# Attention value products issued once per head pair with separate odd-head weights, and interleaved half-array matmuls in the SSD step

A Trainium2 kernel in raw Bass, reviewed for correctness before it was run.

## The reference

~~~python
import math
import jax, jax.numpy as jnp
from jax import lax
import numpy as np
D_MODEL = 1024
BATCH = 1
SEQ = 512
DEPTH = 1
MIX_WIDTH = D_MODEL
SB_WIDTH = D_MODEL // 2
SB_HEADS = 8
SB_HEAD_DIM = SB_WIDTH // SB_HEADS
POOL_WIDTH = MIX_WIDTH - SB_WIDTH
POOL_WINDOWS = (2, 4, 8, 16)
POOL_GROUPS = len(POOL_WINDOWS)
POOL_GROUP_DIM = POOL_WIDTH // POOL_GROUPS
IN_WIDTH = 3 * SB_WIDTH + POOL_WIDTH
D_FF = -(-8 * D_MODEL // (3 * 256)) * 256
Q_BLOCK = 128
N_MOD = 6
EPS = 1e-6
def rmsnorm(x, g):
    xf = x.astype(jnp.float32)
    y = xf * lax.rsqrt(jnp.mean(xf * xf, axis=-1, keepdims=True) + EPS)
    return (y * g.astype(jnp.float32)).astype(x.dtype)
def stick_breaking_attention(q, k, v):
    S = q.shape[2]
    inv_sqrt = 1.0 / math.sqrt(q.shape[-1])
    outs = []
    for i in range(S // Q_BLOCK):
        L = (i + 1) * Q_BLOCK
        qb = q[:, :, i * Q_BLOCK:L].astype(jnp.float32)
        kb = k[:, :, :L].astype(jnp.float32)
        vb = v[:, :, :L].astype(jnp.float32)
        z = jnp.einsum('bhqd,bhkd->bhqk', qb, kb) * inv_sqrt
        t_idx = i * Q_BLOCK + jnp.arange(Q_BLOCK)[:, None]
        s_idx = jnp.arange(L)[None, :]
        mask = s_idx < t_idx
        log1m = jnp.where(mask, -jax.nn.softplus(z), 0.0)
        after = lax.cumsum(log1m, axis=3, reverse=True) - log1m
        logw = jax.nn.log_sigmoid(z) + after
        w = jnp.where(mask, jnp.exp(jnp.where(mask, logw, 0.0)), 0.0)
        outs.append(jnp.einsum('bhqk,bhkd->bhqd', w, vb))
    return jnp.concatenate(outs, axis=2).astype(v.dtype)
def pooling_mixer(u, w_pool, pool_scale):
    B, S, P = u.shape
    uf = u.astype(jnp.float32)
    cs = jnp.concatenate([jnp.zeros((B, 1, P), jnp.float32), jnp.cumsum(uf, axis=1)], axis=1)
    t = jnp.arange(S)
    parts = []
    for g, win in enumerate(POOL_WINDOWS):
        sl = slice(g * POOL_GROUP_DIM, (g + 1) * POOL_GROUP_DIM)
        lo = jnp.maximum(t + 1 - win, 0)
        cnt = (t + 1 - lo).astype(jnp.float32)
        csg = cs[..., sl]
        mean = (csg[:, 1:] - csg[:, lo]) / cnt[None, :, None]
        parts.append(mean - uf[..., sl])
    pooled = jnp.stack(parts, axis=2)
    y = jnp.einsum('bsgc,gcd->bsgd', pooled, w_pool.astype(jnp.float32)).reshape(B, S, P)
    return (y * pool_scale.astype(jnp.float32)).astype(u.dtype)
def first_inputs(seed: int = 0) -> dict:
    key = jax.random.key(seed)
    ks = jax.random.split(key, 16)
    f32 = jnp.float32
    def nrm(k, shape, fan_in):
        return jax.random.normal(k, shape, f32) * fan_in ** -0.5
    def gain(k):
        return 1.0 + 0.05 * jax.random.normal(k, (DEPTH, D_MODEL), f32)
    return {
        "x": jax.random.normal(ks[0], (BATCH, SEQ, D_MODEL), f32),
        "c": jax.random.normal(ks[1], (BATCH, D_MODEL), f32),
        "w_cond": nrm(ks[2], (DEPTH, D_MODEL, N_MOD * D_MODEL), D_MODEL),
        "b_cond": 0.01 * jax.random.normal(ks[3], (DEPTH, N_MOD * D_MODEL), f32),
        "g_mix_pre": gain(ks[4]),
        "g_mix_post": gain(ks[5]),
        "w_in": nrm(ks[6], (DEPTH, D_MODEL, IN_WIDTH), D_MODEL),
        "w_pool": nrm(ks[7], (DEPTH, POOL_GROUPS, POOL_GROUP_DIM, POOL_GROUP_DIM), POOL_GROUP_DIM),
        "pool_scale": 1.0 + 0.1 * jax.random.normal(ks[8], (DEPTH, POOL_WIDTH), f32),
        "w_out": nrm(ks[9], (DEPTH, MIX_WIDTH, D_MODEL), MIX_WIDTH),
        "g_ffn_pre": gain(ks[10]),
        "g_ffn_post": gain(ks[11]),
        "w_gate": nrm(ks[12], (DEPTH, D_MODEL, D_FF), D_MODEL),
        "w_up": nrm(ks[13], (DEPTH, D_MODEL, D_FF), D_MODEL),
        "w_down": nrm(ks[14], (DEPTH, D_FF, D_MODEL), D_FF),
    }
def first_block(x, c, w_cond, b_cond, g_mix_pre, g_mix_post, w_in, w_pool, pool_scale,
              w_out, g_ffn_pre, g_ffn_post, w_gate, w_up, w_down):
    B, S, D = x.shape
    for l in range(DEPTH):
        mod = jax.nn.silu(c) @ w_cond[l] + b_cond[l]
        shift_m, scale_m, gate_m, shift_f, scale_f, gate_f = [
            m[:, None, :] for m in jnp.split(mod, N_MOD, axis=-1)]
        h = rmsnorm(x, g_mix_pre[l]) * (1.0 + scale_m) + shift_m
        proj = h @ w_in[l]
        q, k, v, u = jnp.split(proj, [SB_WIDTH, 2 * SB_WIDTH, 3 * SB_WIDTH], axis=-1)
        to_heads = lambda a: a.reshape(B, S, SB_HEADS, SB_HEAD_DIM).transpose(0, 2, 1, 3)
        attn = stick_breaking_attention(to_heads(q), to_heads(k), to_heads(v))
        attn = attn.transpose(0, 2, 1, 3).reshape(B, S, SB_WIDTH)
        pool = pooling_mixer(u, w_pool[l], pool_scale[l])
        mix = jnp.concatenate([attn, pool], axis=-1) @ w_out[l]
        x = x + gate_m * rmsnorm(mix, g_mix_post[l])
        h = rmsnorm(x, g_ffn_pre[l]) * (1.0 + scale_f) + shift_f
        f = (jax.nn.silu(h @ w_gate[l]) * (h @ w_up[l])) @ w_down[l]
        x = x + gate_f * rmsnorm(f, g_ffn_post[l])
    return x
CHUNK = 64
SSD_EXPAND = 2
SSD_INNER = SSD_EXPAND * D_MODEL
SSD_HEAD_DIM = 64
SSD_HEADS = SSD_INNER // SSD_HEAD_DIM
SSD_GROUPS = 4
SSD_HPG = SSD_HEADS // SSD_GROUPS
SSD_STATE = 128
SSD_CONV = 4
SSD_XBC = SSD_INNER + 2 * SSD_GROUPS * SSD_STATE
SCONV_DIM = D_MODEL
SCONV_K = 3
FFN_HIDDEN = ((8 * D_MODEL + 767) // 768) * 256
IN_SIZES = (SSD_INNER, SSD_XBC, SSD_HEADS, SCONV_DIM, SCONV_DIM, SCONV_DIM, D_MODEL, D_MODEL)
IN_DIM = sum(IN_SIZES)
IN_SPLITS = tuple(int(v) for v in np.cumsum(IN_SIZES)[:-1])
def rmsnorm_2(x, w):
    x32 = x.astype(jnp.float32)
    y = x32 * lax.rsqrt(jnp.mean(x32 * x32, axis=-1, keepdims=True) + EPS)
    return (y * w.astype(jnp.float32)).astype(x.dtype)
def causal_depthwise_conv(x, w):
    k = w.shape[0]
    return lax.conv_general_dilated(
        x, w[:, None, :].astype(x.dtype), window_strides=(1,), padding=[(k - 1, 0)],
        dimension_numbers=('NWC', 'WIO', 'NWC'), feature_group_count=x.shape[-1])
def ssd_chunked_scan(x, dt, a, bm, cm):
    bsz, seqlen = x.shape[0], x.shape[1]
    nc = seqlen // CHUNK
    def to_chunks(t):
        return jnp.moveaxis(t.reshape((bsz, nc, CHUNK) + t.shape[2:]), 1, 0)
    causal = jnp.tril(jnp.ones((CHUNK, CHUNK), dtype=bool))[None, :, :, None, None]
    def step(state, inp):
        xc, dtc, bc, cc = inp
        acum = jnp.cumsum(dtc * a, axis=1)
        seg = acum[:, :, None] - acum[:, None, :]
        decay = jnp.exp(jnp.where(causal, seg, -jnp.inf))
        cb = jnp.einsum('blgn,bsgn->blsg', cc, bc)
        xdt = xc * dtc[..., None]
        scores = cb[..., None] * decay
        y_diag = jnp.einsum('blsgr,bsgrp->blgrp', scores, xdt)
        y_off = jnp.einsum('blgn,bgrpn->blgrp', cc, state) * jnp.exp(acum)[..., None]
        to_end = jnp.exp(acum[:, -1:] - acum)
        new_state = (state * jnp.exp(acum[:, -1])[..., None, None]
                     + jnp.einsum('bsgn,bsgr,bsgrp->bgrpn', bc, to_end, xdt))
        return new_state, y_diag + y_off
    state0 = jnp.zeros((bsz, SSD_GROUPS, SSD_HPG, SSD_HEAD_DIM, SSD_STATE), jnp.float32)
    _, ys = lax.scan(step, state0, (to_chunks(x), to_chunks(dt), to_chunks(bm), to_chunks(cm)))
    return jnp.moveaxis(ys, 0, 1).reshape(x.shape)
def hybrid_mixer(h, w_in, ssd_conv_w, ssd_conv_b, dt_bias, a_log, d_skip, ssd_norm_w,
                 w_ssd_proj, sconv_w, w_sconv_proj, w_o):
    bsz, seqlen, _ = h.shape
    u = h @ w_in
    z, xbc, dt_raw, s_b, s_c, s_x, g_a, g_b = jnp.split(u, IN_SPLITS, axis=-1)
    xbc = jax.nn.silu(causal_depthwise_conv(xbc, ssd_conv_w) + ssd_conv_b)
    xs, bm, cm = jnp.split(xbc, (SSD_INNER, SSD_INNER + SSD_GROUPS * SSD_STATE), axis=-1)
    xs32 = xs.astype(jnp.float32).reshape(bsz, seqlen, SSD_GROUPS, SSD_HPG, SSD_HEAD_DIM)
    dt = jax.nn.softplus(dt_raw.astype(jnp.float32) + dt_bias.astype(jnp.float32))
    dt = dt.reshape(bsz, seqlen, SSD_GROUPS, SSD_HPG)
    a = -jnp.exp(a_log.astype(jnp.float32)).reshape(SSD_GROUPS, SSD_HPG)
    bm32 = bm.astype(jnp.float32).reshape(bsz, seqlen, SSD_GROUPS, SSD_STATE)
    cm32 = cm.astype(jnp.float32).reshape(bsz, seqlen, SSD_GROUPS, SSD_STATE)
    y = ssd_chunked_scan(xs32, dt, a, bm32, cm32)
    y = y + d_skip.astype(jnp.float32).reshape(SSD_GROUPS, SSD_HPG)[..., None] * xs32
    y = y.reshape(bsz, seqlen, SSD_INNER) * jax.nn.silu(z.astype(jnp.float32))
    yg = y.reshape(bsz, seqlen, SSD_GROUPS, SSD_INNER // SSD_GROUPS)
    yg = yg * lax.rsqrt(jnp.mean(yg * yg, axis=-1, keepdims=True) + EPS)
    y = (yg.reshape(bsz, seqlen, SSD_INNER) * ssd_norm_w.astype(jnp.float32)).astype(h.dtype)
    branch_a = y @ w_ssd_proj
    v = causal_depthwise_conv(s_c * s_x, sconv_w)
    branch_b = (s_b * v) @ w_sconv_proj
    merged = jax.nn.sigmoid(g_a) * branch_a + jax.nn.sigmoid(g_b) * branch_b
    return merged @ w_o
def swiglu(h, w_gate, w_up, w_down):
    return (jax.nn.silu(h @ w_gate) * (h @ w_up)) @ w_down
def second_inputs(seed: int = 0) -> dict:
    key = jax.random.key(seed)
    ks = jax.random.split(key, 20)
    f32 = jnp.float32
    def nrm(k, shape, scale):
        return jax.random.normal(k, shape, f32) * scale
    x = jax.random.normal(ks[0], (BATCH, SEQ, D_MODEL), f32)
    dt_init = jnp.exp(jax.random.uniform(ks[5], (DEPTH, SSD_HEADS), f32, np.log(1e-3), np.log(1e-1)))
    dt_bias = dt_init + jnp.log(-jnp.expm1(-dt_init))
    return {
        'x': x,
        'norm_mix_w': 1.0 + nrm(ks[1], (DEPTH, D_MODEL), 0.05),
        'w_in': nrm(ks[2], (DEPTH, D_MODEL, IN_DIM), D_MODEL ** -0.5),
        'ssd_conv_w': nrm(ks[3], (DEPTH, SSD_CONV, SSD_XBC), SSD_CONV ** -0.5),
        'ssd_conv_b': nrm(ks[4], (DEPTH, SSD_XBC), 0.01),
        'dt_bias': dt_bias,
        'a_log': jnp.log(jax.random.uniform(ks[6], (DEPTH, SSD_HEADS), f32, 1.0, 16.0)),
        'd_skip': 1.0 + nrm(ks[7], (DEPTH, SSD_HEADS), 0.1),
        'ssd_norm_w': 1.0 + nrm(ks[8], (DEPTH, SSD_INNER), 0.05),
        'w_ssd_proj': nrm(ks[9], (DEPTH, SSD_INNER, D_MODEL), SSD_INNER ** -0.5),
        'sconv_w': nrm(ks[10], (DEPTH, SCONV_K, SCONV_DIM), SCONV_K ** -0.5),
        'w_sconv_proj': nrm(ks[11], (DEPTH, SCONV_DIM, D_MODEL), SCONV_DIM ** -0.5),
        'w_o': nrm(ks[12], (DEPTH, D_MODEL, D_MODEL), D_MODEL ** -0.5),
        'norm_ffn_w': 1.0 + nrm(ks[13], (DEPTH, D_MODEL), 0.05),
        'w_gate': nrm(ks[14], (DEPTH, D_MODEL, FFN_HIDDEN), D_MODEL ** -0.5),
        'w_up': nrm(ks[15], (DEPTH, D_MODEL, FFN_HIDDEN), D_MODEL ** -0.5),
        'w_down': nrm(ks[16], (DEPTH, FFN_HIDDEN, D_MODEL), FFN_HIDDEN ** -0.5),
        'final_norm_w': 1.0 + nrm(ks[17], (D_MODEL,), 0.05),
    }
def second_block(x, norm_mix_w, w_in, ssd_conv_w, ssd_conv_b, dt_bias, a_log, d_skip, ssd_norm_w,
              w_ssd_proj, sconv_w, w_sconv_proj, w_o, norm_ffn_w, w_gate, w_up, w_down,
              final_norm_w):
    h = x
    for i in range(DEPTH):
        h = h + hybrid_mixer(rmsnorm_2(h, norm_mix_w[i]), w_in[i], ssd_conv_w[i], ssd_conv_b[i],
                             dt_bias[i], a_log[i], d_skip[i], ssd_norm_w[i], w_ssd_proj[i],
                             sconv_w[i], w_sconv_proj[i], w_o[i])
        h = h + swiglu(rmsnorm_2(h, norm_ffn_w[i]), w_gate[i], w_up[i], w_down[i])
    return rmsnorm_2(h, final_norm_w)
def setup_inputs(seed=0):
    out = dict(first_inputs(seed))
    for name, value in second_inputs(seed + 1).items():
        if name != "x":
            out[name + "_2"] = value
    return out
def reference(
    x, c, w_cond, b_cond, g_mix_pre, g_mix_post, w_in, w_pool, pool_scale, w_out, g_ffn_pre,
    g_ffn_post, w_gate, w_up, w_down, norm_mix_w_2, w_in_2, ssd_conv_w_2, ssd_conv_b_2,
    dt_bias_2, a_log_2, d_skip_2, ssd_norm_w_2, w_ssd_proj_2, sconv_w_2, w_sconv_proj_2, w_o_2,
    norm_ffn_w_2, w_gate_2, w_up_2, w_down_2, final_norm_w_2,
):
    x = first_block(
        x, c, w_cond, b_cond, g_mix_pre, g_mix_post, w_in, w_pool, pool_scale, w_out, g_ffn_pre,
        g_ffn_post, w_gate, w_up, w_down,
    )
    return second_block(
        x, norm_mix_w_2, w_in_2, ssd_conv_w_2, ssd_conv_b_2, dt_bias_2, a_log_2, d_skip_2,
        ssd_norm_w_2, w_ssd_proj_2, sconv_w_2, w_sconv_proj_2, w_o_2, norm_ffn_w_2, w_gate_2,
        w_up_2, w_down_2, final_norm_w_2,
    )
_drawn_inputs = setup_inputs
def setup_inputs(seed=0):
    import zlib
    import numpy as np
    out = dict(_drawn_inputs(seed))
    spreads = {}
    factors = {'b_cond': 2.863, 'ssd_conv_b_2': 8.0, 'ssd_norm_w_2': 2.842, 'norm_ffn_w_2': 2.799}
    for name, (base, spread) in spreads.items():
        noise = np.random.default_rng([zlib.crc32(name.encode()), seed]).standard_normal(out[name].shape)
        drawn = base * np.exp(spread * noise) if base else spread * noise
        out[name] = __import__('jax').numpy.asarray(drawn.astype(out[name].dtype))
    for name, factor in factors.items():
        out[name] = (out[name] * factor).astype(out[name].dtype)
    return out
~~~

## The kernel before

This version passed the check below.

Parts that the change does not touch are left out, as marked.

~~~python
from contextlib import ExitStack
import concourse.bass as bass
from concourse import mybir
F32 = mybir.dt.float32
F32R = mybir.dt.float32r
ALU = mybir.AluOpType
ACT = mybir.ActivationFunctionType
P = 128
T = 512
D = 1024
KT = D // P
FT = 2816 // P
NCH = T // P
EPS = 1e-6
RING = 4
R0 = 4
LEAD = 3
HEADS = 8
KEYS = [(0, 0), (1, 512), (3, 896), (2, 1024)]
KCOL = dict(KEYS)
NZ = 1280
PARTS = [(T, NZ - T, [(1, 512), (3, 896), (2, 1024)]), (0, T, [(0, 0)])]
GROUPS = 4
HALF = (slice(0, T // 2), slice(T // 2, T))
POOL_L = (5, 7)
DOWN_K = [(0, 6), (6, 6), (12, 5), (17, 5)]
QKVU = ["q0", "k0", "v0", "q1", "k1", "v1", "u0", "q2", "k2", "v2", "u1", "q3", "k3", "v3", "u2", "u3"]
EARLY = 4
BETWEEN = [("v1",), ("u0",), ("q2", "k2"), ("v2", "u1"), ("q3", "k3"), ("v3",), ("u2",), ("u3",)]
# ... lines 30 to 33 left out
OUT_K = (0, 1, 2, 4, 5, 6, 3, 7)
SUMS_OUT = {(1, 7): (0, 1), (2, 2): (2,), (2, 4): (3,), (2, 5): (4,), (2, 6): (5,), (2, 7): (6,), (3, 0): (7,)}
SUMS_GU1 = {6: (0,), 7: (1, 2)}
FIRST = 2
QUADS = FT // 2 - FIRST
BLOCK_HIGHS = (0, 2, 6, 4, 1, 3, 5)
PRODUCTS = ("A11", "S2", "A12", "S3", "S1", "A22", "S4")
ZBANK = (0, 1, 0, 2, 3, 2, 3)
OPENS = (0, 1, 3, 4)
DN_BANK = (1, 0, 2)
SKIPPED = -len(PRODUCTS) * QUADS % RING
# ... lines 45 to 47 left out
U_SC = U_DN1 + 32
U_WO = U_SC + 104
# ... lines 50 to 52 left out
U_END = U_DN2 + 32
U_ST, U_DN = (U_ST1, U_ST2), (U_DN1, U_DN2)
LOADLESS = U_DN1 - U_GU1 - 2 * FT
# ... lines 56 to 61 left out
FILLED = {8: 0, 9: 1, 0: 8, 1: 9}
QUAD_LOWS = [(s, i) for s in range(QUADS) for i in range(len(PRODUCTS))]
POOL_LOWS = [at for at in QUAD_LOWS if on_pool(*at)]
DVE_LOWS = [at for at in QUAD_LOWS if not on_pool(*at)]
STEPS = 2 * KT
BESIDE = {0: ("sc", 2), 1: ("sc", 3), 2: ("sc", 4), 3: ("bc", 1), 4: ("sc", 5), 5: ("sc", 6), 6: ("sc", 7), 7: ("bc", 2),
          8: ("pj", 0), 9: ("pj", 1), 10: ("pj", 2), 11: ("bc", 3), 12: ("pj", 3), 13: ("pj", 4), 14: ("pj", 5), 15: ("pj", 6)}
PARTS_OF = {"sc": ("c", "x", "b"), "bc": ("B", "C"), "pj": ("gb", "pj")}
# ... lines 70 to 80 left out
MIXER = mixer_units()
AT = {name: U_SC + n for n, name in enumerate(MIXER)}
# ... lines 83 to 87 left out
SUMS = [name for name in MIXER if name[0] != "A1"]
CONVS = [name for name in MIXER if name[0] in ("B", "C", "xs")]
MRG_AT = (0, 4, 1, 5, 2, 6, 3, 7)
JOINTS = 4
H_WO = KT + JOINTS * KT
HL_WO = KT + JOINTS * (KT - len(POOL_L))
RES_WO = JOINTS * KT
PIECES_OUT = [(m, slice(0, T)) for m in range(4)] + [(m, c) for c in HALF for m in range(4, KT)]
PIECES_DN = [(m, slice(0, T)) for m in range(KT - 1)] + [(KT - 1, c) for c in HALF]
N_OUT, N_DN = len(PIECES_OUT), len(PIECES_DN)
V_OUT = 1
V_DN1 = V_OUT + N_OUT + 1
V_SSD = V_DN1 + N_DN
V_WO = V_SSD + 17
V_DN2 = V_WO + 9
MSQ_DN2 = N_OUT + N_DN + KT
_VECS = [("c", 8), ("b_cond", 48), ("g_mix_pre", 8), ("g_mix_post", 8), ("g_ffn_pre", 8), ("g_ffn_post", 8),
# ... lines 105 to 107 left out
V, NV = {}, 0
# ... lines 109 to 111 left out
_CONS = [("ones", 128), ("after", 128), ("upto", 128), ("ident", 128), ("inv", 64)]
NSEL = 12 * P
C, NC = {}, 0
# ... lines 115 to 117 left out
def hybrid_blocks(nc, w8, w22, wcond, wdt, wpool, vecs, cons, atts, sels, xin, out):
    ctx = ExitStack()
    def sb(name, shape, dt=F32, stack=ctx):
        return stack.enter_context(nc.sbuf_tensor(name, shape, dt))
    def sem(name):
        return ctx.enter_context(nc.semaphore(name))
    with ctx:
# ... lines 125 to 137 left out
        x_keep = nc.dram_tensor("x_keep", (P, KT, T), F32, kind="Internal").ap()
        acum_rows = nc.dram_tensor("acum_rows", (32, T), F32, kind="Internal").ap()
# ... lines 140 to 143 left out
        sq = sb("sq", [P, 2, T])
        ssum = sb("ssum", [P, T])
        cvec = sb("cvec", [P, KT])
        mod = sb("mod", [P, 48])
# ... lines 148 to 151 left out
        halves = sb("halves", [P, 32])
        def region(build):
            with ExitStack() as s:
                return build(lambda name, shape, dt=F32, stack=s: sb(name, shape, dt, stack))
        def phase_a(a):
            with ExitStack() as s:
                t = dict(mix1=a("mix1", [P, KT, T], F32, s))
            t.update(h1h=a("h1h", [P, KT, T], F32R))
            with ExitStack() as s:
                t.update(xn=a("xn", [P, KT, T], F32, s))
            t.update(h1l=a("h1l", [P, KT, T], F32R), mixh=a("mixh", [P, KT, T], F32R),
                     mixl=a("mixl", [P, KT, T], F32R), cond=a("cond", [P, RING, 1024]), macc=a("macc", [P, 2, 1024]),
                     att=a("att", [P, 4, P]), late=a("late", [P, 4, P], F32R))
            with ExitStack() as s:
                t.update(az=a("az", [P, NZ], F32, s), sp_=a("sp", [P, NZ], F32, s))
            t.update(sph=a("sph", [P, NZ], F32R), spl=a("spl", [P, NZ], F32R))
            t.update(qh=a("qh", [P, 2, T], F32R), kh=a("kh", [P, 2, T], F32R), vT=a("vT", [P, T]), vtok=a("vtok", [P, 2, NCH, P]),
                     pw=a("pw", [P, NZ]),
                     padA=a("padA", [P, 16 + T]), padB=a("padB", [P, 16 + T]), padC=a("padC", [P, 16 + T]),
                     pooled=a("pooled", [P, T]), wp=a("wp", [P, 4, P]))
            t.update(ql=a("ql", [P, 2, T], F32R), kl=a("kl", [P, 2, T], F32R),
                     pfix=a("pfix", [P, 16]), shifts=a("shifts", [P, KT, 2], F32R), bias=a("bias", [P, 8]))
            return t.values()
        (mix1, h1h, xn, h1l, mixh, mixl, cond, macc, att, late, az, sp_, sph, spl, qh, kh, vT, vtok, pw, padA, padB, padC, pooled, wp,
         ql, kl, pfix, shifts, bias) = region(phase_a)
        def phase_joint(a):
            a("below_hf", [P, KT, T])
            t = dict(hf=a("hf", [P, 2 * KT, T // 2]), mixed_t=a("mixed_t", [P, 4, 4, T // 2]))
            a("above_mixed_t", [P, 4, 1024])
            t.update(ch=a("ch", [P, 7, 4, T // 2], F32R), cl=a("cl", [P, 7, 4, T // 2], F32R),
                     sqx1=a("sqx1", [P, KT, T // 2]), b12h=a("b12h", [P, 4, T // 2], F32R), b12l=a("b12l", [P, 4, T // 2], F32R))
            return t.values()
        hf, mixed_t, ch, cl, sqx1, b12h, b12l = region(phase_joint)
        def phase_f(a):
            ff = {n: a(f"fq{n}", [P, 4, T], F32R) for n in (0, 1, 4, 5, 6, 7, 2, 3)}
            with ExitStack() as s:
                t = dict(mix2=a("mix2", [P, KT, T], F32, s))
            a("over_h3", [P, 2, KT, T])
            t.update(sqx=a("sqx", [P, KT, T // 2]), wdt2=a("wdt2", [P, 64 * KT + 64], F32R), twice=a("twice", [P, 32]),
                     wdtr=a("wdtr", [P, KT, 32]))
# ... lines 192 to 197 left out
            return ff, fh_end, t
        ff_tiles, fh_end, rest = region(phase_f)
        mix2, sqx, wdt2, twice, wdtr, hth, up_2, turn = rest.values()
        def phase_first_quad(a):
            a("below_sg1", [P, 60, T])
            return a("sg1", [P, 2, T]), a("ff1", [P, 2, T])
        sg1, ff1 = region(phase_first_quad)
        def phase_g(a):
            t = dict(h4l=a("h4l", [P, KT, T], F32R))
# ... lines 207 to 214 left out
            t.update(sg2=a("sg2", [P, 2, T]))
            return t.values()
        h4l, ht4, h4h, outT, sg2 = region(phase_g)
        def phase_e(a):
            with ExitStack() as s:
# ... lines 220 to 230 left out
            with ExitStack() as s:
                t.update(mh=a("mh", [P, KT, T], F32R, s), ml=a("ml", [P, KT, T], F32R, s),
                         sga=a("sga", [P, 2, T], F32, s), ta=a("ta", [P, 2, T], F32, s))
            t.update(sgb=a("sgb", [P, 2, T]), dt=a("dt", [P, NCH, 32]), dte=a("dte", [P, NCH, 32]), da=a("da", [P, NCH, 32]),
                     dta=a("dta", [P, NCH, 32]), ea=a("ea", [P, 32]),
                     atok=a("atok", [P, NCH, 32]), toend=a("toend", [P, NCH, 32]), dec=a("dec", [P, NCH, 32]),
                     cbm=a("cbm", [P, NCH, P]))
            t.update(btok=a("btok", [P, NCH, P]), atg=a("atg", [32, T]),
                     xr=a("xr", [P, 2, 3 + T]), cx=a("cx", [P, 2, T]), th=a("th", [P, T]), xs=a("xs", [P, 2, T]),
                     xdt=a("xdt", [P, NCH, P]), xde=a("xde", [P, 3, P]), seg=a("seg", [P, 2, NCH, P]),
                     st=a("st", [P, 3, P]))
            t.update(eab=a("eab", [P, T]), yb=a("yb", [P, T]), gz=a("gz", [P, T]), abc_b=a("abc_b", [P, 2, T]))
            return t.values()
        (cb, pr, cv, yl, yy, yh, vh, vl, x_re, h3h, h3l, mh, ml, sga, ta, sgb, dt, dte, da, dta, ea, atok, toend, dec, cbm,
         btok, atg, xr, cx, th, xs, xdt, xde, seg, st, eab, yb, gz, abc_b) = region(phase_e)
        PR = ctx.enter_context(nc.psum_tensor("PR", [P, 4, T], F32))
        AX = ctx.enter_context(nc.psum_tensor("AX", [P, 4, T], F32))
        AXf = AX[:, :, :].rearrange("p a b -> p (a b)")
        raw_in = [sem(f"raw_in{j}") for j in range(RING)]
        cond_in = [sem(f"cond_in{j}") for j in range(RING)]
# ... lines 251 to 270 left out
        late_ready, z_done, az_ready, e_ready, l_ready, sp_ready, sph_ready, spl_ready = map(
            sem, ("late_ready", "z_done", "az_ready", "e_ready", "l_ready", "sp_ready", "sph_ready", "spl_ready"))
        mask_done, cum_done, w_ready, pv_done, mixh_ready, mixl_ready = map(
            sem, ("mask_done", "cum_done", "w_ready", "pv_done", "mixh_ready", "mixl_ready"))
        pad_zero, pstep, pooled_ready, pooly_done, poolh_ready, pooll_ready = map(
            sem, ("pad_zero", "pstep", "pooled_ready", "pooly_done", "poolh_ready", "pooll_ready"))
# ... lines 277 to 286 left out
        abc_in = [sem(f"abc_in{j}") for j in range(2)]
        th_ready, xs_ready, xtr_done, xdt_ready, xde_ready, seg_ready, ex_ready, sc_ready = map(
            sem, ("th_ready", "xs_ready", "xtr_done", "xdt_ready", "xde_ready", "seg_ready", "ex_ready",
                  "sc_ready"))
        eab_ready, stp_done, st_step, y_done, yb_ready, yo_ready, y2_ready = map(
            sem, ("eab_ready", "stp_done", "st_step", "y_done", "yb_ready", "yo_ready", "y2_ready"))
        thz_ready, sz_ready, yv_ready, vsq_ready, yy_ready = map(
            sem, ("thz_ready", "sz_ready", "yv_ready", "vsq_ready", "yy_ready"))
        yh_ready, yl_ready, sga_ready, ta_ready, mh_ready, ml_ready = map(
            sem, ("yh_ready", "yl_ready", "sga_ready", "ta_ready", "mh_ready", "ml_ready"))
        block = ctx.enter_context(nc.Block())
        def con_(name, lo=0, n=P, rows=P):
            return con[0:rows, C[name] + lo:C[name] + lo + n]
        def vec_(name, k):
            return vec[:, bass.ds(k + V[name], 1)]
        def tile(t, k):
            return t[:, bass.ds(k, 1), :].rearrange("p a b -> p (a b)")
        def freed(name):
            kind, m = name
            if kind in ("B", "C", "xs"):
                return xr_ready, CONVS.index(name) + 1
            return {"c": c_ready, "x": pr_ready, "b": cv_ready, "gb": sgb_ready, "pj": mrg_ready, "z": sz_ready,
                    "ga": sga_ready, "A0": ta_ready}[kind], m + 1
        def bank(name):
            kind, m = name
            return PR[:, SUMS.index(("A0", m) if kind == "A1" else name) % 4, :]
        def in_bank(u):
            return {2: PR[:, 2, :], 3: AX[:, 2, :], EARLY: PR[:, 3, :]}.get(u, PR[:, u % 2, :])
        def xa_high(k):
            return xa_scalar, k + 1
        def h_low(q, k):
            if k in POOL_L:
                return hl_pool, len(POOL_L) * q + POOL_L.index(k) + 1
# ... lines 320 to 566 left out
        def _(pe):
# ... lines 568 to 608 left out
            def mix_sum(q, v):
                pe.wait_ge(vacc, v)
                pe.matmul(AX[:, 0, HALF[q % 2]], con_("ones"), ssum[:, HALF[q % 2]], start=True, stop=True).then_inc(ss_ready, 1)
            def x_sum(q, ks=range(KT)):
                for k in ks:
# ... lines 614 to 623 left out
            def sum_once(n):
                pe.wait_ge(vacc, n)
                pe.matmul(AX[:, 0, :], con_("ones"), ssum[:, :], start=True, stop=True).then_inc(ss_ready, 1)
            def mod_sum(m):
                pe.wait_ge(cond_used, KT * m + KT - 1)
# ... lines 629 to 704 left out
            def shift_columns(u):
                pe.wait_ge(rows_taken, u // 2 + 1)
                for n in (u, u + 1):
                    mm = pe.matmul(AX[:, u // 2 * 3, n:n + 1], pooled[0:2, n * P:(n + 1) * P], con_("ones", 0, 1, rows=2), start=True,
                                   stop=True, skip_group_check=True)
                mm.then_inc(bias_done, 1)
            pe.wait_ge(s_vec, 16)
# ... lines 712 to 750 left out
            def v_turn(p):
# ... lines 752 to 754 left out
                if p >= 2:
                    pe.wait_ge(pooll_ready, p - 1)
                for c in range(NCH):
                    mm = pe.transpose(PR[:, 2, c * P:(c + 1) * P], vT[:, c * P:(c + 1) * P], con_("ident"))
                mm.then_inc(vtr_done, 1)
            def scores(h):
# ... lines 761 to 765 left out
                for n, (_, _, blocks) in enumerate(PARTS):
                    if h >= 1:
                        pe.wait_ge(w_ready, 2 * h - 1 + n)
                    for j, c in blocks:
                        for i, (ks, qs) in enumerate(((kh, qh), (kh, ql), (kl, qh))):
                            mm = pe.matmul(AXf[:, c:c + T - j * P], ks[r, p % 2, j * P:(j + 1) * P], qs[r, p % 2, j * P:T],
                                           start=j != 3 and i == 0, stop=False, skip_group_check=True)
                    mm.then_inc(z_done, 1)
            def later_keys(h):
                for n, (_, _, blocks) in enumerate(PARTS):
                    for part, ready in ((sph, sph_ready), (spl, spl_ready)):
                        pe.wait_ge(ready, 2 * h + n + 1)
                        for j, c in blocks:
                            mm = pe.matmul(AXf[:, c:c + T - j * P], late[:, 2, :], part[:, c:c + T - j * P],
                                           start=False, stop=part is spl and j == NCH - 1, skip_group_check=True)
                            for j2 in range(j + 1, NCH):
                                c2, off = KCOL[j2], c + (j2 - j) * P
                                mm = pe.matmul(AXf[:, off:off + T - j2 * P], late[:, 3, :], part[:, c2:c2 + T - j2 * P],
                                               start=False, stop=part is spl and j2 == NCH - 1, skip_group_check=True)
                    mm.then_inc(cum_done, 1)
            def values(h):
                p, e = h // 2, h % 2
                pe.wait_ge(w_ready, 2 * h + 2)
                pe.wait_ge(vtok_ready, p + 1)
                if e == 0 and p >= 1:
                    pe.wait_ge(mixl_ready, p)
                for j in range(NCH):
                    c = KCOL[j]
                    mm = pe.matmul(AX[64 * e:64 * e + 64, 3, j * P:T], vtok[:, p % 2, j, 64 * e:64 * e + 64],
                                   pw[:, c:c + T - j * P], start=j == 0, stop=j == NCH - 1, skip_group_check=True)
                mm.then_inc(pv_done, 1)
            def out_high(ks):
                pe.wait_ge(qkvu_ready, 16)
                pe.wait_ge(hi_ready, U_OUT + 1)
                for k in ks:
                    pe.wait_ge(*((mixl_ready, k + 1) if k < 4 else (pooll_ready, k - 3)))
                    pe.matmul(PR[:, 0, :], whi[:, 0, k * P:(k + 1) * P], mixh[:, k, :], start=k == OUT_K[0], stop=False)
                    pe.matmul(PR[:, 0, :], whi[:, 0, k * P:(k + 1) * P], mixl[:, k, :], start=False, stop=False)
            def out_low(ks):
                pe.wait_ge(lo_ready, U_OUT + 1)
                for k in ks:
                    mm = pe.matmul(PR[:, 0, :], wlo[:, 0, k * P:(k + 1) * P], mixh[:, k, :], start=False, stop=k == OUT_K[-1])
                if ks[-1] == OUT_K[-1]:
                    mm.then_inc(unit_used, 1)
            def pool_map(g):
# ... lines 811 to 823 left out
            for h in range(HEADS):
                units = [QKVU.index(name) for name in BETWEEN[h]]
                in_unit(units[0])
                later_keys(h)
                for u in units[1:]:
                    in_unit(u)
                if h + 1 < HEADS:
                    scores(h + 1)
                if h in (1, 3, 5):
                    v_turn((h + 1) // 2)
                if h in (2, 4):
                    pool_map(h // 2 - 1)
                if h in (2, 4):
                    mod_sum(1 + h // 2)
                if h == HEADS - 1:
                    out_high(OUT_K[:2])
                values(h)
            out_high(OUT_K[2:4])
            pool_map(3)
            out_high(OUT_K[4:6])
            out_low(OUT_K[:6])
            out_high(OUT_K[6:])
            out_low(OUT_K[6:])
            for m in range(1, 4):
                if m == 2:
                    mod_sum(5)
                    pe.wait_ge(pooll_ready, 4)
                if m == 3:
                    pe.wait_ge(mod_ready, 4)
                unit(U_OUT + m, m, mixh, mixl, 0, KT, PR[:, m, :], order=OUT_K)
            for e, c in enumerate(HALF):
                for j in range(4):
# ... lines 856 to 1011 left out
            def dt_turn():
                pe.wait_ge(dtt_ready, 1)
                pe.wait_ge(wd_zero, 3)
                for c in range(NCH):
                    mm = pe.matmul(AX[:, 0, 32 * c:32 * c + 32], sgb[0:64, 0, c * P:(c + 1) * P], twice[0:64, :],
                                   start=True, stop=True)
                mm.then_inc(dtr_done, 1)
            def dt_running():
# ... lines 1020 to 1023 left out
                mm.then_inc(acum_done, 1)
                for c in range(NCH):
                    mm = pe.matmul(AX[0:32, 0, c * P:(c + 1) * P], da[:, c, :], con_("upto"), start=True, stop=True,
                                   skip_group_check=True)
                mm.then_inc(rows_done, 1)
            def group_start(g):
                if g == 0:
                    pe.wait_ge(rows_ready, 1)
                pe.wait_ge(bc_ready, 2 * g + 2)
                for c in range(NCH):
                    mm = pe.transpose(AX[:, 0, c * P:(c + 1) * P], bcm[:, g, c * P:(c + 1) * P], con_("ident"))
                mm.then_inc(btr_done, 1)
                if g >= 1:
                    pe.wait_ge(yb_ready, 4 * g)
                for c in range(NCH):
                    mm = pe.matmul(AX[:, 2, c * P:(c + 1) * P], bcm[:, g, c * P:(c + 1) * P],
                                   bcm[:, 4 + g, c * P:(c + 1) * P], start=True, stop=True)
                mm.then_inc(cb_done, 1)
            def ssd_first(s):
                g, j = divmod(s, 4)
                pe.wait_ge(xs_ready, s + 1)
                if s >= 1:
                    pe.wait_ge(yo_ready, s)
                for c in range(NCH):
                    mm = pe.transpose(AX[:, 3, c * P:(c + 1) * P], xs[:, s % 2, c * P:(c + 1) * P], con_("ident"))
                mm.then_inc(xtr_done, 1)
            def ssd_states(s):
                pe.wait_ge(xde_ready, s + 1)
                pe.wait_ge(btok_ready, s // 4 + 1)
                for c in range(3):
                    mm = pe.matmul(AX[:, 3, c * P:(c + 1) * P], btok[:, c, :], xde[:, c, :], start=True, stop=True)
                mm.then_inc(stp_done, 1)
            def ssd_second(s):
                pe.wait_ge(cbm_ready, s // 4 + 1)
                if s >= 1:
                    pe.wait_ge(yb_ready, s)
                for e in range(2):
                    pe.wait_ge(sc_ready, 2 * s + e + 1)
                    for c in range(NCH):
                        pe.matmul(AX[64 * e:64 * e + 64, 2, c * P:(c + 1) * P], xdt[:, c, 64 * e:64 * e + 64],
                                  seg[:, e, c, :], start=True, stop=True, skip_group_check=True)
                pe.wait_ge(st_step, 5 * (s + 1))
                for c in range(1, NCH):
                    mm = pe.matmul(AX[:, 3, c * P:(c + 1) * P], st[:, c - 1, :], bcm[:, 4 + s // 4, c * P:(c + 1) * P],
                                   start=True, stop=True)
                mm.then_inc(y_done, 1)
            def group_sum(g):
                pe.wait_ge(vacc, V_SSD + 4 * (g + 1))
                pe.wait_ge(atok_ready, 3)
                pe.wait_ge(ln_ready, g + 9)
                pe.matmul(AX[:, 1, :], con_("ones"), ssum[:, :], start=True, stop=True).then_inc(ss_ready, 1)
            def fill(name):
                if name[0] == "pj":
                    if name[1] == 0:
# ... lines 1078 to 1171 left out
        def _(act):
# ... lines 1173 to 1187 left out
            def rms(n, ready, count, width=D, bank=0, c=slice(0, T), dst=None):
# ... lines 1189 to 1191 left out
                act.wait_ge(ready, count)
                act.activation(dst, AX[:, bank, c], ACT.Ln, bias=vec_("eps", 0), scale=1.0 / width).then_inc(ln_ready, 1)
                act.wait_ge(ln_ready, n)
                act.activation(dst, dst, ACT.Exp, scale=-0.5).then_inc(r_ready, 1)
            def mix_rms(q):
                rms(2 * q + 2, ss_ready, q + 1, c=HALF[q % 2], dst=r_half(q))
# ... lines 1198 to 1205 left out
            def split_half(q, hh, ks, shift=None):
                for k in ks:
# ... lines 1208 to 1211 left out
                    elif k in POOL_L:
                        act.activation(h, h, ACT.Identity, bias=shift(k)).then_inc(hs_ready, 1)
                        act.wait_ge(hs_ready, len(POOL_L) * q + POOL_L.index(k) + 1)
                        ins = act.activation(dst, h, ACT.Copy)
                    else:
                        ins = act.activation(dst, h, ACT.Identity, bias=shift(k))
                    ins.then_inc(hh_ready, 1)
            def h1_high(k):
                act.wait_ge(xa_full, k + 1)
                act.activation(h1h[:, k, :], xn[:, k, :], ACT.Identity, bias=mod[:, k:k + 1]).then_inc(h1_ready, 1)
            for s in (mix_ready, sg_ready):
                act.sem_inc(s, R0)
# ... lines 1224 to 1248 left out
            act.wait_ge(mod_ready, 3)
            act.activation(shifts[:, :, 0], mod[:, 0:KT], ACT.Copy).then_inc(shift_ready, 1)
            for k in range(6):
                h1_high(k)
            hi(0, 4, 4)
            def whole_q(p):
                act.wait_ge(bias_ready, 2 * p + 2)
                act.activation(pw[:, p * T:(p + 1) * T], in_bank(3 * p), ACT.Identity, scale=0.125,
                               bias=bias[:, 4 + p:5 + p]).then_inc(q_whole, 1)
            whole_q(0)
            act.activation(kh[:, 0, :], PR[:, 1, :], ACT.Identity, bias=bias[:, 1:2]).then_inc(qkvu_ready, 1)
            h1_high(6)
            h1_high(7)
# ... lines 1262 to 1271 left out
                    ins = act.activation(kh[:, p % 2, :], in_bank(u), ACT.Copy)
                elif kind == 2:
                    if p >= 1:
                        act.wait_ge(vtr_done, p)
                    ins = act.activation(vT[:, :], PR[:, u % 2, :], ACT.Copy)
                else:
                    if p >= 1:
                        act.wait_ge(pooled_ready, p)
                    else:
                        act.wait_ge(pad_zero, 3)
                    ins = act.activation(padA[:, 16:], PR[:, u % 2, :], ACT.Copy)
                ins.then_inc(qkvu_ready, 1)
            def v_tok(p):
                act.wait_ge(vtr_done, p + 1)
                if p >= 2:
                    act.wait_ge(pv_done, 2 * p - 2)
                act.activation(vtok[:, p % 2, :, :].rearrange("p a b -> p (a b)"), PR[:, 2, :], ACT.Copy).then_inc(
                    vtok_ready, 1)
            def soft(h):
                for n, (c, w, _) in enumerate(PARTS):
                    k, cols = 2 * h + n + 1, slice(c, c + w)
                    act.wait_ge(mask_done, k)
                    if h >= 1:
                        act.wait_ge(sp_ready, k - 2)
                    act.activation(az[:, cols], AXf[:, cols], ACT.Abs).then_inc(az_ready, 1)
                    act.wait_ge(az_ready, k)
                    act.activation(az[:, cols], az[:, cols], ACT.Exp, scale=-1.0).then_inc(e_ready, 1)
                    act.wait_ge(e_ready, k)
                    act.activation(az[:, cols], az[:, cols], ACT.Ln, bias=1.0).then_inc(l_ready, 1)
                for n, (c, w, _) in enumerate(PARTS):
                    act.wait_ge(sp_ready, 2 * h + n + 1)
                    if h >= 1:
                        act.wait_ge(cum_done, 2 * h)
                    act.activation(sph[:, c:c + w], sp_[:, c:c + w], ACT.Copy).then_inc(sph_ready, 1)
            def weights(h):
                for n, (c, w, _) in enumerate(PARTS):
                    act.wait_ge(cum_done, 2 * h + n + 1)
                    if h >= 1:
                        act.wait_ge(pv_done, h)
                    act.activation(pw[:, c:c + w], AXf[:, c:c + w], ACT.Exp).then_inc(w_ready, 1)
            def in_step(u):
                hi(0, 4, u + LEAD)
                in_result(u)
            def pool_high(g):
                act.wait_ge(pooly_done, g + 1)
                act.activation(mixh[:, 4 + g, :], PR[:, 2, :], ACT.Copy, scale=vec_("pool_scale", g)).then_inc(
                    poolh_ready, 1)
            def pair_high(p):
                act.wait_ge(pv_done, 2 * p + 2)
                act.activation(mixh[:, p, :], AX[:, 3, :], ACT.Copy).then_inc(mixh_ready, 1)
            for p in range(2):
                if p == 1:
                    whole_q(p)
                act.wait_ge(q_whole, p + 1)
                act.activation(qh[:, p, :], pw[:, p * T:(p + 1) * T], ACT.Copy).then_inc(qkvu_ready, 1)
            act.wait_ge(bias_ready, 4)
            act.activation(vT[:, :], PR[:, 2, :], ACT.Identity, bias=bias[:, 2:3]).then_inc(qkvu_ready, 1)
            hi(0, 4, 5)
            hi(0, 4, 6)
            in_step(4)
            for h in range(HEADS):
                soft(h)
                if h == 0:
                    v_tok(0)
# ... lines 1336 to 1553 left out
            silu(("B", 0))
            act.activation(ea[:, :], vec[:, V["a_log"]:V["a_log"] + 32], ACT.Exp).then_inc(dt_a, 1)
            act.preload_act_table_set("natural_log_exp_and_others")
            act.wait_ge(dt_v, 4)
            act.activation(dte[:, :, :], dte[:, :, :], ACT.Exp).then_inc(dt_a, 1)
            act.wait_ge(dt_a, 3)
            act.activation(dte[:, :, :], dte[:, :, :], ACT.Ln, bias=1.0).then_inc(dt_a, 1)
            silu(("C", 0))
            for name in beside("sc", 0)[1:] + beside("sc", 1)[:2]:
# ... lines 1563 to 1574 left out
            for s in range(STEPS):
# ... lines 1576 to 1590 left out
                for e in range(2):
                    act.wait_ge(seg_ready, 2 * s + e + 1)
                    act.activation(seg[:, e, :, :], seg[:, e, :, :], ACT.Exp).then_inc(ex_ready, 1)
                for e in range(2):
                    half = slice(64 * e, 64 * e + 64)
# ... lines 1596 to 1680 left out
        def _(dve):
# ... lines 1682 to 1802 left out
            dve.wait_ge(mod_ready, 3)
            dve.tensor_tensor(shifts[:, :, 1], mod[:, 0:KT], shifts[:, :, 0], ALU.subtract).then_inc(shift_ready, 1)
            def rows(u):
                dve.wait_ge(unit_used, u + 2)
                dve.tensor_copy(pooled[0:2, u * P:(u + 2) * P], AX[0:2, 3 - u // 2 * 2, 0:2 * P]).then_inc(rows_taken, 1)
            def columns(u):
                q = 4 + u // 2
                dve.wait_ge(bias_done, u // 2 + 1)
                dve.tensor_copy(bias[:, u:u + 2], AX[:, u // 2 * 3, u:u + 2]).then_inc(bias_ready, 1)
                dve.tensor_scalar(bias[:, q:q + 1], AX[:, u // 2 * 3, 3 * (u // 2):3 * (u // 2) + 1], 0.125, None, ALU.mult).then_inc(
                    bias_ready, 1)
                dve.wait_ge(bias_ready, u + 2)
            def whole_q_low(p):
                dve.wait_ge(qkvu_ready, p + 2)
                dve.tensor_tensor(ql[:, p, :], pw[:, p * T:(p + 1) * T], qh[:, p, :], ALU.subtract).then_inc(qkl_ready, 1)
            for k in range(3):
                h1_lower(k)
# ... lines 1820 to 1856 left out
            def pooling(g):
# ... lines 1858 to 1869 left out
                dve.wait_ge(pstep, counts["pool"])
                dve.tensor_tensor(pooled[:, 0:16], pfix[:, :], padA[:, 16:32], ALU.subtract).then_inc(pooled_ready, 1)
            def pool_low(g):
                dve.wait_ge(poolh_ready, g + 1)
# ... lines 1874 to 1917 left out
            def accumulate(i, per, c, slot, first, v0):
                dve.wait_ge(msq_ready, per * i + (first + c + 1))
                dve.wait_ge(vacc, per * i + (v0 + c))
                dve.tensor_tensor(ssum[:, :], ssum[:, :], sq[:, slot, :], ALU.add).then_inc(vacc, 1)
            def add_piece(pieces, n, first, v0):
                c = pieces[n][1]
                dve.wait_ge(msq_ready, first + n + 1)
                dve.wait_ge(vacc, v0 + n)
                dve.tensor_tensor(ssum[:, c], ssum[:, c], sq[:, n % 2, 0:c.stop - c.start], ALU.add).then_inc(vacc, 1)
            def out_piece(n):
                add_piece(PIECES_OUT, n, 0, V_OUT)
            dve.memset(ssum[:, :], 0.0).then_inc(vacc, 1)
            for n in range(4):
                out_piece(n)
# ... lines 1932 to 2135 left out
            def down_piece(n):
                add_piece(PIECES_DN, n, N_OUT, V_DN1)
            dve.memset(ssum[:, :], 0.0).then_inc(vacc, 1)
            with dve.Fori(0, KT // 2 - 1) as i:
                for b in range(2):
# ... lines 2141 to 2194 left out
            dve.tensor_tensor(dta[:, :, :], AX[:, 0, 0:P].rearrange("p (c h) -> p c h", c=NCH),
                              cols("dt_bias", 0, 32).unsqueeze(1).broadcast_to([P, NCH, 32]), ALU.add).then_inc(dt_v, 1)
            dve.wait_ge(dt_v, 2)
            dve.tensor_scalar(dte[:, :, :], dta[:, :, :], 0.0, None, ALU.max).then_inc(dt_v, 1)
# ... lines 2199 to 2212 left out
            dve.wait_ge(atok_ready, 3)
            def heads(t, s, c0=0, c1=NCH, e0=0, n=2):
                return t[:, c0:c1, 2 * s + e0:2 * s + e0 + n]
            def y_within(s):
# ... lines 2217 to 2228 left out
            def add_square(s):
                g, j = divmod(s, 4)
                dve.wait_ge(vsq_ready, s + 1)
                if j == 0:
                    if g >= 1:
                        dve.wait_ge(ss_ready, g + 4)
                    dve.tensor_copy(ssum[:, :], sq[:, 0, :]).then_inc(vacc, 1)
                else:
                    dve.wait_ge(vacc, V_SSD + s)
                    dve.tensor_tensor(ssum[:, :], ssum[:, :], sq[:, s % 2, :], ALU.add).then_inc(vacc, 1)
            def norm_group(g, tiles=(0, 1, 2, 3)):
                dve.wait_ge(r_ready, g + 10)
# ... lines 2241 to 2244 left out
            for s in range(STEPS):
# ... lines 2246 to 2256 left out
                if j == 0:
                    dve.wait_ge(cb_done, g + 1)
                    dve.tensor_tensor(cbm[:, :, :], AX[:, 2, :].rearrange("p (c l) -> p c l", c=NCH),
                                      con_("upto").unsqueeze(1).broadcast_to([P, NCH, P]), ALU.mult).then_inc(cbm_ready, 1)
                if len(extra) == 3:
                    part(extra[1])
                dve.wait_ge(xtr_done, s + 1)
                dve.tensor_tensor(xdt[:, :, :].rearrange("p c (e d) -> p c e d", e=2),
                                  AX[:, 3, :].rearrange("p (c e d) -> p c e d", c=NCH, e=2),
                                  spread(heads(dte, s), [P, NCH, 2, 64]), ALU.mult).then_inc(xdt_ready, 1)
                dve.wait_ge(xdt_ready, s + 1)
                dve.tensor_tensor(xde[:, :, :].rearrange("p c (e d) -> p c e d", e=2),
# ... lines 2269 to 2291 left out
                for e in range(2):
                    dve.wait_ge(ex_ready, 2 * s + e + 1)
                    dve.tensor_tensor(seg[:, e, :, :], seg[:, e, :, :], cbm[:, :, :], ALU.mult).then_inc(sc_ready, 1)
                if j in (1, 2) and g >= 1:
                    norm_group(g - 1, (0, 1) if j == 1 else (2, 3))
# ... lines 2297 to 2316 left out
            dve.wait_ge(s_back, 16)
            dve.memset(ssum[:, :], 0.0).then_inc(vacc, 1)
            with dve.Fori(0, 2) as i:
                for j in range(4):
# ... lines 2321 to 2361 left out
            dve.wait_ge(s_restored, 32)
            dve.memset(ssum[:, :], 0.0).then_inc(vacc, 1)
            def down_tile(i, b):
                dve.wait_ge(unit_used, 8 * i + (U_DN2 + 4 * b + 4))
# ... lines 2366 to 2378 left out
def kernel(**inputs):
# ... lines 2380 to 2430 left out
    args = [nc.dram_tensor(n, v.shape, F32, kind="ExternalInput").ap() for n, v in arrays.items()]
    out = nc.dram_tensor("out", (P, KT, T), F32, kind="ExternalOutput").ap()
# ... lines 2433 to 2436 left out
~~~

## The change

The change places the 64-column matmuls of two heads next to each other on the tensor engine, so that the halves at output partitions 0 and 64 can run together. Attention weights of odd heads get their own storage, made of `ssum` for the first 512 columns and a new tile `pw_odd` for the other 768. `values` then runs once per pair and alternates the two heads at each key block. `pv_done` now counts pairs, and `ssd_second` alternates its two heads in the same way.

~~~diff
--- before.py
+++ after.py
@@ -169,12 +169,12 @@
                      pw=a("pw", [P, NZ]),
                      padA=a("padA", [P, 16 + T]), padB=a("padB", [P, 16 + T]), padC=a("padC", [P, 16 + T]),
                      pooled=a("pooled", [P, T]), wp=a("wp", [P, 4, P]))
             t.update(ql=a("ql", [P, 2, T], F32R), kl=a("kl", [P, 2, T], F32R),
-                     pfix=a("pfix", [P, 16]), shifts=a("shifts", [P, KT, 2], F32R), bias=a("bias", [P, 8]))
+                     pw_odd=a("pw_odd", [P, NZ - T]), pfix=a("pfix", [P, 16]), shifts=a("shifts", [P, KT, 2], F32R), bias=a("bias", [P, 8]))
             return t.values()
         (mix1, h1h, xn, h1l, mixh, mixl, cond, macc, att, late, az, sp_, sph, spl, qh, kh, vT, vtok, pw, padA, padB, padC, pooled, wp,
-         ql, kl, pfix, shifts, bias) = region(phase_a)
+         ql, kl, pw_odd, pfix, shifts, bias) = region(phase_a)
         def phase_joint(a):
             a("below_hf", [P, KT, T])
             t = dict(hf=a("hf", [P, 2 * KT, T // 2]), mixed_t=a("mixed_t", [P, 4, 4, T // 2]))
             a("above_mixed_t", [P, 4, 1024])
@@ -300,8 +300,12 @@
         def vec_(name, k):
             return vec[:, bass.ds(k + V[name], 1)]
         def tile(t, k):
             return t[:, bass.ds(k, 1), :].rearrange("p a b -> p (a b)")
+        def weight_cols(h, c, w):
+            if h % 2 == 0:
+                return pw[:, c:c + w]
+            return ssum[:, c:c + w] if c < T else pw_odd[:, c - T:c - T + w]
         def freed(name):
             kind, m = name
             if kind in ("B", "C", "xs"):
                 return xr_ready, CONVS.index(name) + 1
@@ -782,18 +786,18 @@
                                 c2, off = KCOL[j2], c + (j2 - j) * P
                                 mm = pe.matmul(AXf[:, off:off + T - j2 * P], late[:, 3, :], part[:, c2:c2 + T - j2 * P],
                                                start=False, stop=part is spl and j2 == NCH - 1, skip_group_check=True)
                     mm.then_inc(cum_done, 1)
-            def values(h):
-                p, e = h // 2, h % 2
-                pe.wait_ge(w_ready, 2 * h + 2)
+            def values(p):
+                pe.wait_ge(w_ready, 4 * p + 4)
                 pe.wait_ge(vtok_ready, p + 1)
-                if e == 0 and p >= 1:
+                if p >= 1:
                     pe.wait_ge(mixl_ready, p)
                 for j in range(NCH):
-                    c = KCOL[j]
-                    mm = pe.matmul(AX[64 * e:64 * e + 64, 3, j * P:T], vtok[:, p % 2, j, 64 * e:64 * e + 64],
-                                   pw[:, c:c + T - j * P], start=j == 0, stop=j == NCH - 1, skip_group_check=True)
+                    for e in range(2):
+                        mm = pe.matmul(AX[64 * e:64 * e + 64, 3, j * P:T], vtok[:, p % 2, j, 64 * e:64 * e + 64],
+                                       weight_cols(2 * p + e, KCOL[j], T - j * P), start=j == 0, stop=j == NCH - 1,
+                                       skip_group_check=True)
                 mm.then_inc(pv_done, 1)
             def out_high(ks):
                 pe.wait_ge(qkvu_ready, 16)
                 pe.wait_ge(hi_ready, U_OUT + 1)
@@ -836,9 +840,10 @@
                 if h in (2, 4):
                     mod_sum(1 + h // 2)
                 if h == HEADS - 1:
                     out_high(OUT_K[:2])
-                values(h)
+                if h % 2:
+                    values(h // 2)
             out_high(OUT_K[2:4])
             pool_map(3)
             out_high(OUT_K[4:6])
             out_low(OUT_K[:6])
@@ -1056,11 +1061,11 @@
             def ssd_second(s):
                 pe.wait_ge(cbm_ready, s // 4 + 1)
                 if s >= 1:
                     pe.wait_ge(yb_ready, s)
-                for e in range(2):
-                    pe.wait_ge(sc_ready, 2 * s + e + 1)
-                    for c in range(NCH):
+                pe.wait_ge(sc_ready, 2 * s + 2)
+                for c in range(NCH):
+                    for e in range(2):
                         pe.matmul(AX[64 * e:64 * e + 64, 2, c * P:(c + 1) * P], xdt[:, c, 64 * e:64 * e + 64],
                                   seg[:, e, c, :], start=True, stop=True, skip_group_check=True)
                 pe.wait_ge(st_step, 5 * (s + 1))
                 for c in range(1, NCH):
@@ -1283,9 +1288,9 @@
                 ins.then_inc(qkvu_ready, 1)
             def v_tok(p):
                 act.wait_ge(vtr_done, p + 1)
                 if p >= 2:
-                    act.wait_ge(pv_done, 2 * p - 2)
+                    act.wait_ge(pv_done, p - 1)
                 act.activation(vtok[:, p % 2, :, :].rearrange("p a b -> p (a b)"), PR[:, 2, :], ACT.Copy).then_inc(
                     vtok_ready, 1)
             def soft(h):
                 for n, (c, w, _) in enumerate(PARTS):
@@ -1305,20 +1310,20 @@
                     act.activation(sph[:, c:c + w], sp_[:, c:c + w], ACT.Copy).then_inc(sph_ready, 1)
             def weights(h):
                 for n, (c, w, _) in enumerate(PARTS):
                     act.wait_ge(cum_done, 2 * h + n + 1)
-                    if h >= 1:
-                        act.wait_ge(pv_done, h)
-                    act.activation(pw[:, c:c + w], AXf[:, c:c + w], ACT.Exp).then_inc(w_ready, 1)
+                    if h >= 2:
+                        act.wait_ge(pv_done, h // 2)
+                    act.activation(weight_cols(h, c, w), AXf[:, c:c + w], ACT.Exp).then_inc(w_ready, 1)
             def in_step(u):
                 hi(0, 4, u + LEAD)
                 in_result(u)
             def pool_high(g):
                 act.wait_ge(pooly_done, g + 1)
                 act.activation(mixh[:, 4 + g, :], PR[:, 2, :], ACT.Copy, scale=vec_("pool_scale", g)).then_inc(
                     poolh_ready, 1)
             def pair_high(p):
-                act.wait_ge(pv_done, 2 * p + 2)
+                act.wait_ge(pv_done, p + 1)
                 act.activation(mixh[:, p, :], AX[:, 3, :], ACT.Copy).then_inc(mixh_ready, 1)
             for p in range(2):
                 if p == 1:
                     whole_q(p)
~~~

## The check

The check is the build for the chip, then a run in the instruction-level simulator with its race detector on. The run must end, and the outputs must be finite and agree with the reference within bounds. The ways it can end:

A. it passes
B. a data race: two accesses to the same memory (SBUF, PSUM or DRAM) that nothing orders, a PSUM bank conflict among them
C. a semaphore race: a wait that different increments can meet, or an increment or clear that is not ordered with a wait and can change what the wait sees
D. deadlock or hang: instructions wait on each other for ever, whether the build finds the cycle, the simulator stops, or the run times out
E. NaN or inf turns up in an output or on the way
F. wrong values: finite, but they differ from the reference by more than the check allows
G. a read of memory that was never written or still holds another tile's data, or an access out of bounds
H. the build refuses the kernel: no space, an operand or instruction that the hardware rules do not allow, or a check of the builder such as low-precision accumulation
I. the chip stops the program with an error

## The review, before the run

**Odd-head layout.** `weights(h)` writes `(c, w) = (512, 768)` and then `(0, 512)`. For odd `h` these go to `pw_odd[:, 0:768]` and `ssum[:, 0:512]`. `values` reads key block 0 at `ssum[0:512]`. Blocks 1, 3 and 2 are at `pw_odd` 0:384, 384:512 and 512:768. No read crosses the two tiles, every byte read has been written, and all tiles are F32 as before.

**Reuse of weights.** Heads 2p and 2p+1 wait for `pv_done >= p`, so the previous pair's reads are finished. Head 1 drops its wait but writes different storage from head 0. `values(p)` waits `w_ready >= 4p+4`, which is two increments for each of 2p+2 heads.

**`ssum` borrowed during attention.** This place deserves the least trust. `V_OUT = 1` and `out_piece` starts from `msq_ready` 1, so the memset before `out_piece` is the first `vacc` increment. No earlier sum went through that path.

The memset must come after `values(3)`. The low part of pair 3 needs AX bank 3, which GpSimd cannot read, so it belongs on the vector engine. It must precede `out_piece(0)`, whose input depends on it, and only the memset stands directly before that loop. The chain is `pv_done` 4, `mixh_ready` 4, vector low part, memset. Any use of `ssum` for the first norm would precede the projections feeding head 1.

**`pv_done` counts.**
- `v_tok(p)` waits `p - 1`, so `values(p-2)` has released `vtok[:, p % 2]`.
- `pair_high(p)` waits `p + 1`.
- Both name the same moment as the old even counts.
- An unchanged waiter in omitted code could hang, but no visible one remains.

**Deadlock.** The odd-head call keeps its place on PE. Its `vtok_ready` and `mixl_ready` waits now come one head later, and the scalar engine's waits are equal or weaker. Head 1's weights no longer wait for any product. `scores(h + 1)` still depends on `w_ready` only. No new cycle appears.

**PSUM accumulation in AX bank 3.** Two groups are now open at once, each with `start=j == 0`. The Trainium skill's PSUM page says a first matmul clears written bits over its bank and the quadrants it writes, and that groups in different quadrants are independent. Outputs 0:64 and 64:128 use quadrants 0–1 and 2–3. The `j == 0` matmul covers all 512 columns, so later blocks add correctly. The same page permits different column tiles to access the bank together. `mixl_ready >= p` protects the previous pair's result, and the final matmul's increment follows both heads in PE order.

**`mod_sum` between pairs.** Its bank is not shown, but the `mod_ready` wait before unit 3 writes `PR[:, 3, :]` points to PR bank 3, clear of AX bank 3.

**`ssd_second`.** The wait becomes `sc_ready >= 2s+2`. The vector engine produces both from `ex_ready`, and PE signals nothing between the two heads, so no cycle arises. Every product is `start=True, stop=True`, so interleaving cannot lose a partial sum.

**Space and aliases.** Summing tiles, phase A ended near 35,672 floats per partition and now ends near 36,440. If the h3 pair in phase E ends at 24,576, as `over_h3` implies, the later tiles add about 11,942 and reach about 36,518. The addition then fits under an existing maximum, while a full 1,280-column tile would not. `pw_odd` would overlap `abc_b`, whose loads come long after attention. The phase_joint tiles end near 34,816.

**Numerics.** Products and per-head key order are unchanged.

Chances: A 87%, B 3%, C 1%, D 3%, E 1%, F 2%, G 1%, H 2%, I 0%.

Forecast: A

## The result

The version passed the check. It also gave the right result on a Trainium2 chip.

## Which parts matter

Each of these was run through the same check:

- the change without its part at lines 786 to 840 (from `def values(h):`) of the kernel before: failed with a data race ("PsumBankConflict: PSUM bank conflict (core 0): Activation READ(AX) and the earlier PE WRITE(AX) both use PSUM bank 7, partitions 64-95, and nothing orders them: the earlier instruction is PE instruction #328 and engine Activation is only synchronized with PE instructions through #324. Two engines may not access one 2048-byte PSUM bank within the same 32-partition quadrant at the same time, reads included and whether or not their bytes overlap (here partitions 64-127 on PE and 0-127 on Activation): the bank is one single-ported RAM per partition and the h")
- the change without its part at lines 1060 to 1062 (from `for e in range(2):`) of the kernel before: passed the check
- the change without its part at lines 1309 to 1320 (from `if h >= 1:`) of the kernel before: deadlocked ("DeadlockException: Deadlock detected! / simulate(): machine quiescent with 35 timeline(s) still parked — deadlock: /   core 0 I-11338: parked on SemWait { wait: SyncWait { sync_type: semaphore, id: 184, ant_name: Some("pv_done"), wait_mode: sem_ge_imm, wait_value: Some(1), wait_reg: None }, receive_overhead_ns: 8 }")

## Why

**Counting `pv_done` by pair.** `values` now runs in the odd trips and increments `pv_done` once each, so the count ends at 4 instead of 8. The visible waiters, all on the scalar engine, were rewritten to match: the old per-head counts 2p-2, h and 2p+2 became `act.wait_ge(pv_done, p - 1)`, `act.wait_ge(pv_done, h // 2)` and `act.wait_ge(pv_done, p + 1)`. Two runs show that producer and waiters must move together.

With the old `values(h)` and its old call kept, `pv_done` still rose once per head. `pair_high(0)` then needed only 1, which `values(0)` alone supplies, while `values(1)` may still be writing partitions 64–127 of the bank. The run failed with a PSUM bank conflict between an Activation read of AX on partitions 0-127 and a PE write on 64-127. That fits `mixh[:, p, :]` being read from `AX[:, 3, :]` during an odd head's product. Which pair was hit is not printed.

With the old `weights` and `pair_high` kept, the run deadlocked on `pv_done` at 1. The waiter is `weights(1)`. On the scalar engine its wait stands before its first `w_ready` increment, which would be the third. On PE, trip h = 1 first runs `scores(2)`, which waits for `w_ready` 3 and 4. Only after that comes `values(0)`, which waits for 4 and alone would give `pv_done` 1. So each engine needed the other. `v_tok(2)` also waits for 1, but first needs a third `vtr_done`, which comes in trip 3 after `values(0)`.

**Separate weights for odd heads.** Head 1 no longer waits for head 0's products, so it must not overwrite `pw`. `weight_cols` sends it to `ssum` and `pw_odd`. The stores are (512, 768) and (0, 512). The reads start at columns 0, 512, 1024 and 896 with lengths 512, 384, 256 and 128, so none crosses from `ssum` into `pw_odd`. Heads 2p and 2p+1 both wait for `pv_done >= p`, so the previous pair's reads are over.

**Weights ready before use.** `values(p)` waits `w_ready >= 4p + 4`, two increments for each of 2p + 2 heads. For the first three pairs, `scores(h + 1)` has already waited for the same count on PE. For the last pair there is no `scores(8)`, so this line carries the order. A wait of 2p + 2 would have left head 7 uncovered there (not run).

**Two open groups in AX bank 3.** Both heads set `start=j == 0`, and that matmul covers all 512 columns of its half. Head 0 writes quadrants 0–1 and head 1 quadrants 2–3. The Trainium skill's page "PSUM — Partial Sum Buffer" says a first matmul clears bits only in the quadrants it writes. In a shared quadrant, the second start would have cleared the first head's written bits too (not run).

**Borrowing `ssum`.** `dve.memset(ssum[:, :], 0.0)` must follow `values(3)`. `V_OUT = 1` makes it the first `vacc` increment. The first output unit needs `mixl_ready` 4, and the low part appears to read AX bank 3, since `values` waits for `mixl_ready` before it rewrites that bank, so it probably runs on the vector engine ahead of the memset. That line is left out. The clean race detector agrees with this.

**`ssd_second`.** Leaving this part out also passed, so passing the check does not depend on it. Each product there has `start=True, stop=True`, so the order of heads loses nothing.

**Not settled.** No run tested `pw_odd` placed elsewhere, so the free space and aliases are known only to be sufficient. No timing is shown.

## On a chip

A simulator pass leaves open whether adjacent matmuls at column tiles 0 and 64, with two groups open in one bank, keep separate sums when they overlap on the array; the Trainium skill's pages "PSUM — Partial Sum Buffer" and "TensorE: Matmul & The Clock Gate" support that they do. Here the chip run also gave the right result, which covers this kernel's values but says nothing about its speed.

## The review in hindsight

The forecast was right. The deciding step was the `pv_done` section: it checked the waits of `v_tok` and `pair_high` as pair counts, with those of `weights` covered under "Reuse of weights", and found that "Both name the same moment as the old even counts." The runs bear that out, since keeping old per-head code on either side of the semaphore broke the kernel. Naming the borrowed `ssum` as the least trusted place was reasonable, and the chain from `values(3)` to the memset agrees with the clean race detector. The quadrant argument for the two open groups and the point that `ssd_second` can be interleaved freely also stand.

Two steps claimed slightly more than was shown. "`scores(h + 1)` still depends on `w_ready` only" covers a function whose first lines are left out. The space figures likewise rest partly on omitted tiles; the build confirms only that they fit. The review also did not note that `scores(2)` precedes `values(0)` and already waits for `w_ready` 4. That line shows why head 1's old wait had to go, and that only the last pair relies on the new wait in `values`.

## What to carry to other kernels

When a producer's increment changes from once per item to once per group, recompute every wait on that semaphore in the same change: here old per-head increments with new waits gave a PSUM bank conflict, and old waits with the new producer gave a deadlock. When a product is delayed until two items are ready, give the second item its own storage and drop its wait on the first, because that wait closes a cycle. Before leaving two accumulation groups that each begin with a start open in one PSUM bank on trn2, check that no 32-partition quadrant is written by both.
